# A change to a kernel

A Trainium2 kernel in Tile. Each change is traced through the code before it is run; then its result is given, and at the end why.

## The inputs

From the reference program:

~~~python
D_MODEL = 1024
BATCH = 1
SEQ = 512
DEPTH = 1
D_RNN = 1344
RNN_BLOCKS = 16
RNN_BLOCK_W = D_RNN // RNN_BLOCKS
RNN_CONV_W = 4
LRU_C = 8.0
N_HEADS = 16
N_KV = 4
HEAD_DIM = 64
GROUP = N_HEADS // N_KV
CMP_LEN = 32
CMP_STRIDE = 16
CMP_HIDDEN = 128
SEL_LEN = 64
N_SELECT = 16
WINDOW = 512
Q_BLOCK = 64
D_FF = 3 * D_MODEL
FFN_CONV_W = 3
EPS = 1e-6
NEG = -1e30
FORCE = 1e6
kernel_name = 'hybrid_rglru_nsa_convffn'
_drawn_inputs = setup_inputs
def setup_inputs(seed: int = 0) -> dict:
    key = jax.random.key(seed)
    k = jax.random.split(key, 28)
    def nrm(kk, shape, scale):
        return jax.random.normal(kk, shape, jnp.float32) * scale
    d, hd = D_MODEL, HEAD_DIM
    n_in = 2 * D_RNN + N_HEADS * hd + 6 * N_KV * hd + 3 * N_HEADS + 2 * d
    u = jax.random.uniform(k[9], (D_RNN,), jnp.float32, 0.9, 0.999)
    sg = u ** (1.0 / LRU_C)
    lam = jnp.log(sg) - jnp.log1p(-sg)
    return {
        'x': nrm(k[0], (BATCH, SEQ, d), 1.0),
        'norm1_g': 1.0 + nrm(k[1], (d,), 0.02),
        'w_in': nrm(k[2], (d, n_in), d ** -0.5),
        'rnn_conv_w': nrm(k[3], (RNN_CONV_W, D_RNN), RNN_CONV_W ** -0.5),
        'rnn_conv_b': nrm(k[4], (D_RNN,), 0.02),
        'rg_w_a': nrm(k[5], (RNN_BLOCKS, RNN_BLOCK_W, RNN_BLOCK_W), RNN_BLOCK_W ** -0.5),
        'rg_b_a': nrm(k[6], (D_RNN,), 0.02),
        'rg_w_x': nrm(k[7], (RNN_BLOCKS, RNN_BLOCK_W, RNN_BLOCK_W), RNN_BLOCK_W ** -0.5),
        'rg_b_x': nrm(k[8], (D_RNN,), 0.02),
        'lru_lambda': lam,
        'w_rnn_out': nrm(k[10], (D_RNN, d), D_RNN ** -0.5),
        'q_norm_g': 1.0 + nrm(k[11], (hd,), 0.02),
        'k_cmp_norm_g': 1.0 + nrm(k[12], (hd,), 0.02),
        'k_slc_norm_g': 1.0 + nrm(k[13], (hd,), 0.02),
        'k_win_norm_g': 1.0 + nrm(k[14], (hd,), 0.02),
        'cmp_pe_k': nrm(k[15], (CMP_LEN, hd), 0.1),
        'cmp_w1_k': nrm(k[16], (CMP_LEN * hd, CMP_HIDDEN), (CMP_LEN * hd) ** -0.5),
        'cmp_w2_k': nrm(k[17], (CMP_HIDDEN, hd), CMP_HIDDEN ** -0.5),
        'cmp_pe_v': nrm(k[18], (CMP_LEN, hd), 0.1),
        'cmp_w1_v': nrm(k[19], (CMP_LEN * hd, CMP_HIDDEN), (CMP_LEN * hd) ** -0.5),
        'cmp_w2_v': nrm(k[20], (CMP_HIDDEN, hd), CMP_HIDDEN ** -0.5),
        'w_attn_out': nrm(k[21], (N_HEADS * hd, d), (N_HEADS * hd) ** -0.5),
        'w_out': nrm(k[22], (d, d), d ** -0.5),
        'norm2_g': 1.0 + nrm(k[23], (d,), 0.02),
        'w_up': nrm(k[24], (d, 2 * D_FF), d ** -0.5),
        'ffn_conv_w': nrm(k[25], (FFN_CONV_W, 2 * D_FF), FFN_CONV_W ** -0.5),
        'ffn_conv_b': nrm(k[26], (2 * D_FF,), 0.02),
        'w_down': nrm(k[27], (D_FF, d), D_FF ** -0.5),
    }
def setup_inputs(seed=0):
    import zlib
    import numpy as np
    out = dict(_drawn_inputs(seed))
    spreads = {}
    factors = {'norm1_g': 6.662,
     'rg_b_a': 24.75,
     'rg_b_x': 8.0,
     'q_norm_g': 8.0,
     'k_cmp_norm_g': 50.155,
     'k_slc_norm_g': 8.0,
     'k_win_norm_g': 8.0,
     'cmp_pe_k': 8.0,
     'cmp_pe_v': 27.536,
     'norm2_g': 15.532,
     'ffn_conv_b': 15.375,
     'rnn_conv_b': 3.635}
    for name, (base, spread) in spreads.items():
        noise = np.random.default_rng([zlib.crc32(name.encode()), seed]).standard_normal(out[name].shape)
        drawn = base * np.exp(spread * noise) if base else spread * noise
        out[name] = jnp.asarray(drawn.astype(out[name].dtype))
    for name, factor in factors.items():
        out[name] = (out[name] * factor).astype(out[name].dtype)
    return out
~~~

## The kernel

This version passes the check below. Parts that the changes do not touch are left out, as marked.

~~~python
from contextlib import ExitStack
import numpy as np
import concourse.bass as bass
import concourse.tile as tile
from concourse import mybir
F32 = mybir.dt.float32
F32R = mybir.dt.float32r
I32 = mybir.dt.int32
AF = mybir.ActivationFunctionType
ALU = mybir.AluOpType
AX = mybir.AxisListType
PSUM = bass.MemoryType.PSUM
S = 512
D = 1024
D_RNN = 1344
D_FF = 3072
CH = 126
NCH = 11
NEG = -8e30
EPS = 1e-6
KO = D // 128
FC = D_FF // 128
P_G1, P_G2, P_KS, P_KW, P_KC, P_QG = 0, 8, 16, 17, 18, 19
P_CW, P_CB, P_BA, P_BX, P_LAM = 20, 64, 75, 86, 97
P_FW, P_FB = 108, 252
NP_ = 300
C_ID, C_ONE, C_MASK, C_CM, C_C01, C_BO, C_RM = 0, 128, 256, 768, 896, 1024, 1026
NC_ = 1030
def weight_plan():
    p = [("kc", 0, 1024), ("kc", 1, 1024), ("vc", 0, 1024), ("vc", 1, 1024)]
    p += [("w1k", 0, 1024), ("w1k", 1, 1024), ("ks", 0, 1024), ("kw", 0, 1024)]
    p += [("w1v", 0, 1024), ("w1v", 1, 1024), ("q", 0, 1024), ("q", 1, 1024), ("w2", 0, 192)]
    p += [("v0", 0, 912), ("v0", 1, 912), ("v0", 2, 608)]
    p += [("q", 2, 1024), ("q", 3, 1024), ("mga", 0, 1024), ("mga", 1, 1024)]
    p += [("ks", 1, 1024), ("kw", 1, 1024), ("v1", 0, 1024), ("v1", 1, 1024)]
    p += [("q", c, 1024) for c in range(4, 8)]
    p += [("mga", c, 1024) for c in range(2, 8)]
    p += [("ao", c, 1024) for c in range(8)]
    for b in range(3):
        for t in range(2 * b, min(2 * b + 2, 6)):
            for c in range(2 * t, min(2 * t + 2, NCH)):
                p.append(("rx", c, 1024))
            p.append(("rg", t, 1024 if t < 5 else 256))
        if b:
            p += [("rgate", c, 1024) for c in range(4 * b - 4, 4 * b)]
    p += [("rgate", c, 1024) for c in range(8, NCH)]
    for m in range(8):
        p += [("mgr", m, 1024), ("ro", 2 * m, 768), ("ro", 2 * m + 1, 640)]
    p += [("wo", c, 1024) for c in range(8)]
    for j in range(FC):
        p += [("up", j, 1024), ("up", FC + j, 1024)]
    p += [("dn", c, 1024) for c in range(24)]
    return p
PLAN = weight_plan()
WIDX = {(n, c): i for i, (n, c, _) in enumerate(PLAN)}
class Kern:
    def __init__(self, tc, nc, a, out, dbg=None):
        self.tc, self.nc, self.a, self.out = tc, nc, a, out
        self.dbg = dbg or {}
        self.wpos = 0
        self.wready = {}
    def _wprep(self, i):
        nc = self.nc
        name, c, n = PLAN[i]
        raw = self.wp.tile([128, 1024], F32, name="wraw", bufs=2)
        nc.sync.dma_start(raw[:, :n], self.a["w"][i, :, :n])
        hi = self.wp.tile([128, 1024], F32R, name="whi", bufs=3)
        lo = self.wp.tile([128, 1024], F32R, name="wlo", bufs=3)
        nc.scalar.copy(hi[:, :n], raw[:, :n])
        nc.vector.tensor_sub(lo[:, :n], raw[:, :n], hi[:, :n].bitcast(F32))
        self.wready[(name, c)] = (hi, lo)
    def w(self, name, c, ahead=1):
        i = WIDX[(name, c)]
        while self.wpos <= min(i + ahead, len(PLAN) - 1):
            self._wprep(self.wpos)
            self.wpos += 1
        return self.wready.pop((name, c))
    def mm3(self, ps, wt, cols, rhs, first, last):
        nc = self.nc
        wh, wl = wt
        xh, xl = rhs
        nc.tensor.matmul(ps, wh[:, cols], xh, start=first, stop=False)
        nc.tensor.matmul(ps, wh[:, cols], xl, start=False, stop=False)
        nc.tensor.matmul(ps, wl[:, cols], xh, start=False, stop=last)
    def proj(self, name, c, ps=None):
        wt = self.w(name, c)
        if ps is None:
            ps = self.ps.tile([128, S], F32, name="mm", bufs=self.mmb)
        for k in range(KO):
            self.mm3(ps, wt, slice(128 * k, 128 * k + 128), (self.xh[:, k], self.xl[:, k]), k == 0, k == KO - 1)
        return ps
    def split(self, hi, lo, src):
        self.nc.scalar.copy(hi, src)
        self.nc.vector.tensor_sub(lo, src, hi.bitcast(F32))
    def rsqrt(self, y, m, t):
        v = self.nc.vector
        v.tensor_scalar(y.bitcast(I32), m.bitcast(I32), -0.5, 1597463007.0, op0=ALU.mult, op1=ALU.add)
        for _ in range(3):
            v.tensor_mul(t, y, y)
            v.scalar_tensor_tensor(t, t, -0.5, m, ALU.mult, ALU.mult)
            v.scalar_tensor_tensor(y, t, 1.5, y, ALU.add, ALU.mult)
    def norm_in(self, k, x, gcol):
        nc = self.nc
        g = self.pp[:, gcol + k:gcol + k + 1]
        nc.scalar.activation(self.xh[:, k], x, AF.Copy, scale=g)
        nc.vector.scalar_tensor_tensor(self.xl[:, k], x, g, self.xh[:, k].bitcast(F32), ALU.mult, ALU.subtract)
    def norm_sq(self, k, x, msp, pool):
        nc = self.nc
        sq = pool.tile([128, S], F32, name="sq", bufs=2)
        sqh = pool.tile([128, S], F32R, name="sqh", bufs=2)
        sql = pool.tile([128, S], F32R, name="sql", bufs=2)
        nc.scalar.activation(sq, x, AF.Square)
        self.split(sqh, sql, sq)
        nc.tensor.matmul(msp, self.ones, sqh, start=(k == 0), stop=False)
        nc.tensor.matmul(msp, self.ones, sql, start=False, stop=(k == KO - 1))
    def norm_fin(self, msp, pool):
        nc = self.nc
        m = pool.tile([128, S], F32, name="sq", bufs=2)
        t = pool.tile([128, S], F32, name="sqt", bufs=1)
        nc.vector.tensor_scalar(m, msp, 1.0 / D, EPS, op0=ALU.mult, op1=ALU.add)
        self.rsqrt(self.rstd, m, t)
    def build(self):
        tc, nc, a = self.tc, self.nc, self.a
        tp = lambda name, **kw: tc.tile_pool(name=name, bufs=1, reuse_waits="tile", **kw)
        L = ExitStack()
        with L:
            self.cst = L.enter_context(tp("cst"))
            self.wp = L.enter_context(tp("wp"))
            xp = L.enter_context(tp("xp"))
            self.pp = self.cst.tile([128, NP_], F32, name="pp")
            self.cc = self.cst.tile([128, NC_], F32, name="cc")
            self.ones = self.cst.tile([128, 128], F32R, name="ones")
            self.rstd = self.cst.tile([128, S], F32, name="rstd")
            self.rstdt = self.cst.tile([128, 4], F32, name="rstdt")
# ... lines 135 to 138 left out
            self.xh = xp.tile([128, KO, S], F32R, name="xh")
            self.xl = xp.tile([128, KO, S], F32R, name="xl")
            R = ExitStack()
            with R:
                R2 = ExitStack()
                with R2:
                    with tp("psA", space=PSUM) as self.ps:
                        self.mmb = 2
                        with tp("at") as self.at:
                            with tp("ea1", side="right") as self.ea:
                                self.norm1()
                            with tp("ea2", side="right") as self.ea:
                                self.before_heads()
                            mgp = R.enter_context(tp("mgp", side="right"))
                            self.mga = mgp.tile([128, KO, S], F32, name="mga")
                            otp = R2.enter_context(tp("otp", side="right"))
                            self.ot = otp.tile([128, KO, S], F32, name="ot")
                            self.heads()
                    PB = ExitStack()
                    self.ps = PB.enter_context(tp("psB", space=PSUM))
                    self.mmb = 7
                    with tp("otl", side="right") as otl:
                        self.attn_out(otl)
                with tp("hgp", side="right") as hgp:
                    self.hgh = hgp.tile([128, NCH, S], F32R, name="hgh")
                    self.hgl = hgp.tile([128, NCH, S], F32R, name="hgl")
                    with tp("rnn") as self.rn:
                        self.rnn()
                    mdp = L.enter_context(tp("mdp"))
                    self.xn = mdp.tile([128, KO, S], F32, name="xn")
                    with tp("mrg") as self.mr:
                        self.mh = self.mr.tile([128, KO, S], F32R, name="mh")
                        self.ml = self.mr.tile([128, KO, S], F32R, name="ml")
                        self.merge()
                        self.w_out()
            with tp("ff") as self.ff:
                self.ffn()
            PB.close()
    def norm1(self):
        nc, a, at = self.nc, self.a, self.ea
        x = at.tile([128, KO, S], F32, name="x")
        msp = self.ps.tile([128, S], F32, name="misc")
        with self.tc.high_priority():
            for k in range(KO):
                nc.sync.dma_start(x[:, k], a["x"][:, k])
            for k in range(KO):
                self.norm_in(k, x[:, k], P_G1)
        for k in range(KO):
            self.norm_sq(k, x[:, k], msp, at)
        self.norm_fin(msp, at)
        pt = self.ps.tile([128, S], F32, name="T", bufs=2)
        for t in range(4):
            nc.tensor.transpose(pt[:, 128 * t:128 * t + 128], self.rstd[:, 128 * t:128 * t + 128], self.ident)
        nc.vector.tensor_copy(self.rstdt, pt.rearrange("p (t c) -> p t c", t=4)[:, :, 0])
        self.rstd2t = self.cst.tile([128, 4], F32, name="rstd2t")
        nc.vector.tensor_mul(self.rstd2t, self.rstdt, self.rstdt)
        nc.vector.tensor_scalar(self.rstd2t, self.rstd2t, 1.0 / 64, None, op0=ALU.mult)
    def before_heads(self):
        nc, at = self.nc, self.at
        self.gkq = self.cst.tile([128, 3], F32, name="gkq")
        nc.vector.tensor_scalar(self.gkq, self.pp[:, P_KS:P_KS + 3], self.pp[:, P_QG:P_QG + 1], None, op0=ALU.mult)
        self.G = at.tile([128, 4, 48], F32, name="G")
        self.kfull, self.kraw, self.qs, self.rq, self.V = {}, {}, {}, {}, {}
        self.compress_in("k")
        self.compress_in("v")
        self.compress_hid("k")
        self.k_pair(0)
        self.k_fin(0)
        self.k_fin(1)
        self.compress_hid("v")
        self.q_proj(0)
        self.q_proj(1)
        self.q_norm(0)
        self.compress_out()
        self.v_pair(0)
    def heads(self):
        fills = {0: [("q", 2)], 1: [("q", 3), ("qn", 1)], 2: [("mga", 0)], 3: [("mga", 1)],
                 4: [("k", 1), ("kf", 2)], 5: [("v", 1)], 6: [("q", 4)], 7: [("q", 5), ("qn", 2)],
                 8: [("kf", 3), ("q", 6)], 9: [("q", 7), ("qn", 3)],
                 10: [("mga", 2)], 11: [("mga", 3)], 12: [("mga", 4)], 13: [("mga", 5)],
                 14: [("mga", 6)], 15: [("mga", 7)]}
        for h in range(16):
            if h % 4 == 0:
                self.cmp_kv(h // 4)
            self.head(h, lambda h=h: [self.fill(*f) for f in fills[h]])
    def fill(self, kind, c):
        nc = self.nc
        if kind == "q":
            self.q_proj(c)
        elif kind == "qn":
            self.q_norm(c)
        elif kind == "k":
            self.k_pair(c)
        elif kind == "kf":
            self.k_fin(c)
        elif kind == "v":
            self.v_pair(c)
        else:
            ps = self.proj("mga", c)
            nc.vector.tensor_mul(self.mga[:, c], ps, self.rstd)
    def compress_in(self, kind):
        nc, at = self.nc, self.ea
        f = at.tile([128, 4, 8, 35], F32, name="cf", bufs=1)
        nc.sync.dma_start(f[:, :, :, 32:35], self.a["pe" + kind])
        for c in range(2):
            ps = self.proj(kind + "c", c)
            pv = ps.rearrange("p (q m s) -> p s m q", q=32, m=8, s=2)
            rv = self.rstd.rearrange("p (q m s) -> p s m q", q=32, m=8, s=2)
            for g in range(2):
# ... lines 248 to 251 left out
        ch = at.tile([128, 2, 4, 8, 35], F32R, name="ch" + kind, tag="ch", bufs=2)
# ... lines 253 to 256 left out
    def compress_hid(self, kind):
        nc, at = self.nc, self.ea
        ch = getattr(self, "ch" + kind)
        ps = self.ps.tile([128, 2, 4, 34], F32, name="mm", bufs=self.mmb)
# ... lines 261 to 270 left out
        t = at.tile([128, 4, 34], F32, name="ct", bufs=2)
        nc.scalar.copy(t, ps[:, 1])
        nc.vector.tensor_add(t, t, ps[:, 0])
        b = at.tile([128, 1], F32, name="cb", bufs=2)
        nc.vector.tensor_copy(b, t[:, 0, 32:33])
        hid = at.tile([128, 4, 32], F32, name="hid" + kind)
        nc.scalar.activation(hid, t[:, :, 0:32], AF.Gelu_apprx_tanh, bias=b)
        setattr(self, "hid" + kind, hid)
    def compress_out(self):
        nc, at, keep = self.nc, self.ea, self.at
        w2h, w2l = self.w("w2", 0)
        hk = at.tile([128, 2, 128], F32R, name="hk")
        self.split(hk[:, 0], hk[:, 1], self.hidk.rearrange("p g i -> p (g i)"))
        ps = self.ps.tile([128, 128], F32, name="mm", bufs=self.mmb)
        self.mm3(ps, (w2h, w2l), slice(0, 128), (hk[:, 0], hk[:, 1]), True, True)
        kc = at.tile([128, 128], F32, name="kcn")
        k2 = at.tile([128, 128], F32, name="kc2")
        y = at.tile([128, 128], F32, name="kcy")
        t = at.tile([128, 128], F32, name="kct")
        nc.scalar.copy(kc, ps)
        nc.scalar.activation(k2, ps, AF.Square)
        ms = self.ps.tile([128, 128], F32, name="T", bufs=2)
        nc.tensor.matmul(ms, self.cc[:, C_ONE:C_ONE + 128], k2, start=True, stop=True)
        nc.vector.tensor_scalar(k2, ms, 1.0 / 128, EPS, op0=ALU.mult, op1=ALU.add)
        self.rsqrt(y, k2, t)
        nc.vector.scalar_tensor_tensor(kc, kc, self.gkq[:, 2:3], y, ALU.mult, ALU.mult)
        self.kcs = keep.tile([128, 4, 2, 32], F32R, name="kcs")
        kv = kc.rearrange("p (g i) -> p g i", g=4)
        self.split(self.kcs[:, :, 0], self.kcs[:, :, 1], kv)
        hv = at.tile([128, 4, 4, 32], F32R, name="hv")
        hvl = at.tile([128, 4, 4, 32], F32R, name="hvl")
        for r in range(4):
            nc.scalar.copy(hv[:, :, r], self.hidv)
            nc.vector.tensor_sub(hvl[:, :, r], self.hidv, hv[:, :, r].bitcast(F32))
        self.vc2 = []
        for g in range(4):
            ps = self.ps.tile([128, 64], F32, name="mm", bufs=self.mmb)
            lh = hv[:, g].rearrange("p r i -> p (r i)")
            ll = hvl[:, g].rearrange("p r i -> p (r i)")
            nc.tensor.matmul(ps, lh, w2h[:, 128:192], start=True, stop=False)
            nc.tensor.matmul(ps, lh, w2l[:, 128:192], start=False, stop=False)
            nc.tensor.matmul(ps, ll, w2h[:, 128:192], start=False, stop=True)
            v2 = keep.tile([128, 2, 64], F32R, name=f"vc2{g}")
            self.split(v2[:, 0], v2[:, 1], ps)
            self.vc2.append(v2)
    def head_ms(self, ps, tag):
        nc, at = self.nc, self.at
        sq = at.tile([128, S], F32, name="hsq", bufs=1)
        nc.scalar.activation(sq, ps, AF.Square)
        ms = self.ps.tile([128, 4, 2], F32, name="misc")
        for t in range(4):
            nc.tensor.matmul(ms[:, t], sq[:, 128 * t:128 * t + 128], self.cc[:, C_BO:C_BO + 2], start=True, stop=True)
        return ms
    def head_rms(self, dst, msb, n, post):
        nc, at = self.nc, self.at
        bc = lambda t: t.rearrange("p (t o) -> p t o", o=1).to_broadcast([128, 4, n])
        y = at.tile([128, 4, n], F32, name="rmy", bufs=2)
        t = at.tile([128, 4, n], F32, name="rmt", bufs=2)
        nc.vector.tensor_tensor(msb, msb, bc(self.rstd2t), ALU.mult)
        nc.vector.tensor_scalar(msb, msb, EPS, None, op0=ALU.add)
        self.rsqrt(y, msb, t)
        nc.vector.scalar_tensor_tensor(dst, y, post, bc(self.rstdt), ALU.mult, ALU.mult)
    def k_pair(self, p):
        nc, at = self.nc, self.at
        raws = []
        msb = at.tile([128, 4, 4], F32, name="kms", bufs=2)
        for x, name in enumerate(("ks", "kw")):
            ps = self.proj(name, p)
            raw = at.tile([128, S], F32, name="kraw", bufs=2)
            ms = self.head_ms(ps, "k")
            nc.scalar.copy(raw, ps)
            nc.vector.tensor_copy(msb[:, :, 2 * x:2 * x + 2], ms)
            raws.append(raw)
        rk = at.tile([128, 4, 4], F32, name="rk", bufs=2)
        self.head_rms(rk, msb, 4, 1.0)
        for x in range(2):
            pb = self.ps.tile([128, S], F32, name="T", bufs=2)
            for t in range(4):
                e = at.tile([128, 2, 64], F32, name="rke", bufs=2)
                nc.vector.tensor_copy(e, rk[:, t, 2 * x:2 * x + 2].rearrange("p (g o) -> p g o", o=1).to_broadcast([128, 2, 64]))
                nc.tensor.transpose(pb[:, 128 * t:128 * t + 128], e.rearrange("p g o -> p (g o)"), self.ident)
            nc.vector.scalar_tensor_tensor(raws[x], raws[x], self.gkq[:, x:x + 1], pb, ALU.mult, ALU.mult)
        self.kraw[p] = raws
    def k_fin(self, g):
        nc, at = self.nc, self.at
        kh = at.tile([128, 2, S], F32R, name="kh", bufs=2)
        kl = at.tile([128, 2, S], F32R, name="kl", bufs=2)
        self.kfull[g] = (kh, kl)
        i = slice(64 * (g % 2), 64 * (g % 2) + 64)
        o = slice(64 - i.start, 128 - i.start)
        for x, raw in enumerate(self.kraw[g // 2]):
            nc.scalar.copy(kh[i, x], raw[i])
            nc.vector.tensor_sub(kl[i, x], raw[i], kh[i, x].bitcast(F32))
            nc.scalar.copy(kh[o, x], kh[i, x].bitcast(F32))
            nc.vector.tensor_copy(kl[o, x], kl[i, x].bitcast(F32))
    def q_proj(self, c):
        nc, at = self.nc, self.at
        ps = self.proj("q", c)
        ms = self.head_ms(ps, "q")
        if c % 2 == 0:
            self.qms = at.tile([128, 4, 4], F32, name="qms", bufs=2)
        nc.vector.tensor_copy(self.qms[:, :, 2 * (c % 2):2 * (c % 2) + 2], ms)
        for g in range(2):
            q = at.tile([128, S], F32R, name="qs", bufs=6)
# ... lines 375 to 379 left out
    def q_norm(self, g):
        rq = self.at.tile([128, 4, 4], F32, name="rq", bufs=2)
        self.head_rms(rq, self.qms, 4, 0.125)
        self.rq[g] = rq
    def v_pair(self, p):
        nc, at = self.nc, self.at
        n, kk = (304, 3) if p == 0 else (256, 4)
        ws = [self.w(f"v{p}", j, ahead=0) for j in range(-(-KO // kk))]
        for t in range(4):
            ps = self.ps.tile([128, n], F32, name="mm", bufs=self.mmb)
            for k in range(KO):
                wh, wl = ws[k // kk]
                col = slice(n * (k % kk), n * (k % kk) + n)
                tok = slice(128 * t, 128 * t + 128)
                nc.tensor.matmul(ps, self.xh[:, k, tok], wh[:, col], start=(k == 0), stop=False)
                nc.tensor.matmul(ps, self.xh[:, k, tok], wl[:, col], start=False, stop=False)
                nc.tensor.matmul(ps, self.xl[:, k, tok], wh[:, col], start=False, stop=(k == KO - 1))
            rs = self.rstdt[:, t:t + 1]
            v = at.tile([128, 4, 128], F32R, name="v", bufs=8)
            pv = ps[:, 0:256].rearrange("p (a d) -> p a d", a=4)
            nc.scalar.activation(v[:, :, 0:64], pv, AF.Copy, scale=rs)
            nc.vector.scalar_tensor_tensor(v[:, :, 64:128], pv, rs, v[:, :, 0:64].bitcast(F32), ALU.mult, ALU.subtract)
            self.V[(p, t)] = v
            if p == 0:
                nc.scalar.activation(self.G[:, t], ps[:, 256:304], AF.Sigmoid, scale=rs)
    def cmp_kv(self, g):
        nc, at = self.nc, self.at
        s = at.tile([128, 4, 4, 32], F32, name="cs", bufs=1)
        lo = at.tile([128, 4, 4, 32], F32, name="cl", bufs=1)
        cm = self.cc[:, C_CM:C_CM + 128].rearrange("p (o t i) -> p o t i", o=1, t=4)
        c01 = self.cc[:, C_C01:C_C01 + 128].rearrange("p (t i) -> p t i", t=4)
        for r2 in range(2):
            ps = self.ps.tile([128, 2, 4, 64], F32, name="S", bufs=2)
            for r in range(2):
                q = self.qs[4 * g + 2 * r2 + r]
                for t in range(4):
                    nc.tensor.matmul(ps[:, r, t], q[:, 128 * t:128 * t + 128],
                                     self.kcs[:, g].rearrange("p s i -> p (s i)"), start=True, stop=True)
            hh = slice(2 * r2, 2 * r2 + 2)
            nc.vector.tensor_copy(lo[:, hh], ps[:, :, :, 32:64])
            for r in range(2):
                nc.vector.tensor_tensor(s[:, 2 * r2 + r], ps[:, r, :, 0:32], lo[:, 2 * r2 + r], ALU.add)
        for r in range(4):
            nc.vector.tensor_tensor(s[:, r], s[:, r], cm[:, 0], ALU.add)
        s3 = s.rearrange("p r t i -> p (r t) i")
        l3 = lo.rearrange("p r t i -> p (r t) i")
        m = at.tile([128, 16], F32, name="cmx", bufs=2)
        nc.vector.tensor_reduce(m, s3, axis=AX.X, op=ALU.max)
        b16 = lambda t: t.rearrange("p (a o) -> p a o", o=1).to_broadcast([128, 16, 32])
        rqt = at.tile([128, 4, 4], F32, name="rqt", bufs=2)
        nc.vector.tensor_copy(rqt, self.rq[g].rearrange("p t r -> p r t"))
        nc.vector.tensor_tensor(s3, s3, b16(m), ALU.subtract)
        nc.vector.tensor_tensor(s3, s3, b16(rqt.rearrange("p r t -> p (r t)")), ALU.mult)
        nc.scalar.activation(s3, s3, AF.Exp)
        sm = at.tile([128, 16], F32, name="csm", bufs=2)
        nc.vector.tensor_reduce(sm, s3, axis=AX.X, op=ALU.add)
        nc.vector.reciprocal(sm, sm)
        gv = self.G.rearrange("p t (h x) -> p x h t", x=3)[:, 0, 4 * g:4 * g + 4]
        sm3 = sm.rearrange("p (r t) -> p r t", r=4)
        nc.vector.tensor_tensor(sm3, sm3, gv, ALU.mult)
        for r in range(4):
            nc.vector.tensor_tensor(s[:, r], s[:, r], c01, ALU.mult)
        p = at.tile([128, 4, 4, 32], F32, name="cl", bufs=1)
        nc.vector.tensor_tensor(p.rearrange("p t r i -> p r t i"), s,
                                sm.rearrange("p (r t o) -> p r t o", r=4, o=1).to_broadcast([128, 4, 4, 32]), ALU.mult)
        T = self.ps.tile([128, S], F32, name="T", bufs=2)
        for t in range(4):
            nc.tensor.transpose(T[:, 128 * t:128 * t + 128], p[:, t].rearrange("p r i -> p (r i)"), self.ident)
        ph = at.tile([128, S], F32R, name="cph", bufs=1)
        pl = at.tile([128, S], F32R, name="cpl", bufs=1)
        self.split(ph, pl, T)
        self.pc = (ph, pl)
        rm = self.cc[:, C_RM:C_RM + 4].rearrange("p (r o) -> p r o", o=1).to_broadcast([128, 4, 64])
        self.vcp = at.tile([128, 4, 128], F32R, name="vcp", bufs=1)
        for k in range(2):
            nc.vector.tensor_tensor(self.vcp[:, :, 64 * k:64 * k + 64],
                                    self.vc2[g][:, k:k + 1].bitcast(F32).to_broadcast([128, 4, 64]), rm, ALU.mult)
    def head(self, h, fill):
        nc, at = self.nc, self.at
        g, p = h // 4, h // 8
        q = self.qs[h]
        kh, kl = self.kfull[g]
        mx = at.tile([128, 2, 4], F32, name="mx", bufs=2)
        sm = at.tile([128, 2, 4], F32, name="sm", bufs=2)
        bs = at.tile([128, 2, 4], F32, name="bs", bufs=2)
        s = {}
        for i in range(4):
            n = 128 * (i + 1)
            for x in range(2):
                s[i, x] = at.tile([128, n], F32, name=f"s{i}", bufs=3)
            qt = q[:, 128 * i:128 * i + 128]
            mask = self.cc[:, C_MASK + 384 - 128 * i:C_MASK + 512]
            for xs in ([slice(0, 2)] if i < 2 else [slice(0, 1), slice(1, 2)]):
                w = xs.stop - xs.start
                ps = self.ps.tile([128, w, n], F32, name="S", bufs=2)
                nc.tensor.matmul(ps, qt, kh[:, xs, 0:n], start=True, stop=False)
                nc.tensor.matmul(ps, qt, kl[:, xs, 0:n], start=False, stop=True)
                for x in range(xs.start, xs.stop):
                    nc.vector.tensor_tensor_reduce(s[i, x], ps[:, x - xs.start], mask, 1.0, -3e38, ALU.add, ALU.max,
                                                   mx[:, x, i:i + 1])
        rq = self.rq[g][:, :, h % 4:h % 4 + 1]
        for x in range(2):
            nc.vector.scalar_tensor_tensor(bs[:, x], mx[:, x], -1.0, rq.rearrange("p t o -> p (t o)"), ALU.mult, ALU.mult)
        for i in range(4):
            for x in range(2):
                nc.scalar.activation(s[i, x], s[i, x], AF.Exp, bias=bs[:, x, i:i + 1], scale=rq[:, i],
                                     accum_out=sm[:, x, i:i + 1])
        nc.vector.reciprocal(sm, sm)
        gv = self.G.rearrange("p t (h x) -> p h x t", x=3)[:, h, 1:3]
        nc.vector.tensor_tensor(sm, sm, gv, ALU.mult)
        for i in range(4):
            for x in range(2):
                nc.vector.tensor_scalar(s[i, x], s[i, x], sm[:, x, i:i + 1], None, op0=ALU.mult)
        fill()
        O = self.ps.tile([128, S], F32, name="O", bufs=1)
        first = [True]
        def pv(lhsT, rhs, q0, last=False):
            for n, r in enumerate(rhs):
                nc.tensor.matmul(O[:, q0:S], lhsT, r, start=first[0], stop=(last and n == 1))
                first[0] = False
        pv(self.vcp[:, h % 4], self.pc, 0)
        banks = [[(0, 0)], [(0, 1), (0, 3)], [(1, 0)], [(1, 1), (1, 3)], [(0, 2), (1, 2)]]
        for bi, bank in enumerate(banks):
            T = self.ps.tile([128, S], F32, name="T", bufs=2)
            off = 0
            for x, j in bank:
                for i in range(j, 4):
                    nc.tensor.transpose(T[:, off:off + 128], s[i, x][:, 128 * j:128 * j + 128], self.ident)
                    off += 128
            th = at.tile([128, S], F32R, name="pth", bufs=4)
            tl = at.tile([128, S], F32R, name="ptl", bufs=4)
            self.split(th, tl, T)
            off = 0
            for x, j in bank:
                n = S - 128 * j
                pv(self.V[(p, j)][:, 2 * x + g % 2], (th[:, off:off + n], tl[:, off:off + n]), 128 * j,
                   last=(bi == 4 and x == 1))
                off += n
        o = slice(64 * (h % 2), 64 * (h % 2) + 64)
        t = at.tile([128, S], F32, name="ol", bufs=1)
        nc.scalar.copy(t[0:64], O[64:128])
        nc.vector.tensor_tensor(self.ot[o, h // 2], O[0:64], t[0:64], ALU.add)
    def attn_out(self, otl):
        nc = self.nc
        oh = otl.tile([128, KO, S], F32R, name="oh")
        ol = otl.tile([128, KO, S], F32R, name="ol")
        for k in range(KO):
            self.split(oh[:, k], ol[:, k], self.ot[:, k])
        for k in range(KO):
            nc.scalar.activation(self.mga[:, k], self.mga[:, k], AF.Sigmoid)
        for m in range(8):
            wt = self.w("ao", m)
            ps = self.ps.tile([128, S], F32, name="mm", bufs=self.mmb)
            for k in range(KO):
                self.mm3(ps, wt, slice(128 * k, 128 * k + 128), (oh[:, k], ol[:, k]), k == 0, k == KO - 1)
            nc.vector.tensor_mul(self.mga[:, m], ps, self.mga[:, m])
    def lru_c8(self):
        nc, rn = self.nc, self.rn
        lam = self.pp[:, P_LAM:P_LAM + NCH]
        c8 = rn.tile([128, NCH], F32, name="c8")
        t = rn.tile([128, NCH], F32, name="lt")
        y = rn.tile([128, NCH], F32, name="ly")
        s = rn.tile([128, NCH], F32, name="ls")
        v = nc.vector
        v.tensor_scalar(t, lam, -1.0, None, op0=ALU.mult)
        v.tensor_tensor(t, t, lam, ALU.max)
        nc.scalar.activation(y, t, AF.Exp, scale=-1.0)
        v.tensor_scalar(t, y, 2.0, None, op0=ALU.add)
        v.reciprocal(t, t)
        v.tensor_mul(s, y, t)
        v.tensor_mul(t, s, s)
        v.tensor_scalar(y, t, 2.0 / 19, 2.0 / 17, op0=ALU.mult, op1=ALU.add)
        for n in range(15, 0, -2):
            v.tensor_mul(y, y, t)
            v.tensor_scalar(y, y, 2.0 / n, None, op0=ALU.add)
        v.tensor_mul(y, y, s)
        v.tensor_scalar(t, lam, 0.0, None, op0=ALU.min)
        v.tensor_sub(t, t, y)
        v.tensor_scalar(c8, t, 8.0, None, op0=ALU.mult)
        return c8
    def rnn(self):
        nc, rn = self.nc, self.rn
        pc = lambda base, c: self.pp[:, base + c:base + c + 1]
        c8 = self.lru_c8()
        hs = {}
        def rx(c):
            ps = self.proj("rx", c)
            u = rn.tile([128, S + 3], F32, name="u", bufs=2)
            nc.gpsimd.memset(u[:, 0:3], 0.0)
            nc.vector.tensor_mul(u[:, 3:], ps, self.rstd)
            xc = rn.tile([128, S], F32, name="xc", bufs=4)
            nc.scalar.activation(xc, u[:, 3:], AF.Identity, bias=pc(P_CB, c), scale=pc(P_CW, 3 * NCH + c))
            for j in range(3):
                nc.vector.scalar_tensor_tensor(xc, u[:, j:j + S], pc(P_CW, j * NCH + c), xc, ALU.mult, ALU.add)
            xch = rn.tile([128, S], F32R, name="xch", bufs=3)
            xcl = rn.tile([128, S], F32R, name="xcl", bufs=3)
            self.split(xch, xcl, xc)
            return xc, xch, xcl
        def gates(t, xs):
            wt = self.w("rg", t)
            n = len(xs)
            res = []
            for o in range(n):
                c = 2 * t + o
                pss = []
                for gi in range(2):
                    ps = self.ps.tile([128, S], F32, name="mm", bufs=self.mmb)
                    for i in range(n):
                        b = (gi * n + o) * n + i
                        self.mm3(ps, wt, slice(128 * b, 128 * b + 128), xs[i][1:], i == 0, i == n - 1)
                    pss.append(ps)
                r = rn.tile([128, S], F32, name="r", bufs=6)
                iv = rn.tile([128, S], F32, name="iv", bufs=6)
                nc.scalar.activation(r, pss[0], AF.Sigmoid, bias=pc(P_BA, c))
                nc.scalar.activation(iv, pss[1], AF.Sigmoid, bias=pc(P_BX, c))
                nc.vector.tensor_mul(iv, iv, xs[o][0])
                res.append((c, r, iv))
            return res
        def scan(batch):
            av, tm = {}, {}
            for c, r, iv in batch:
                av[c] = rn.tile([128, S], F32, name="a", bufs=4)
                nc.scalar.activation(av[c], r, AF.Exp, scale=c8[:, c:c + 1])
                nc.scalar.activation(r, r, AF.Tanh, scale=c8[:, c:c + 1])
                tm[c] = rn.tile([128, S], F32, name="tm", bufs=4)
                nc.vector.tensor_mul(tm[c], av[c], av[c])
                nc.vector.scalar_tensor_tensor(tm[c], tm[c], 1.0, r, ALU.add, ALU.mult)
            for c, r, iv in batch:
                nc.scalar.activation(tm[c], tm[c], AF.Sqrt, scale=-1.0)
                nc.vector.tensor_mul(iv, iv, tm[c])
                nc.vector.tensor_tensor_scan(tm[c], av[c], iv, 0.0, ALU.mult, ALU.add)
                hs[c] = tm[c]
        def rgate(cs):
            gs = {}
            for c in cs:
                ps = self.proj("rgate", c)
                gs[c] = rn.tile([128, S], F32, name="g", bufs=2)
                nc.vector.tensor_mul(gs[c], ps, self.rstd)
                nc.scalar.activation(gs[c], gs[c], AF.Gelu_apprx_tanh)
                nc.vector.tensor_mul(gs[c], gs[c], hs[c])
                self.split(self.hgh[:, c], self.hgl[:, c], gs[c])
        for b in range(3):
            batch = []
            for t in range(2 * b, min(2 * b + 2, 6)):
                xs = [rx(c) for c in range(2 * t, min(2 * t + 2, NCH))]
                batch += gates(t, xs)
            if b:
                rgate(range(4 * b - 4, 4 * b))
            scan(batch)
        rgate(range(8, NCH))
    def merge(self):
        nc, mr = self.nc, self.mr
        for m in range(8):
            pg = self.proj("mgr", m)
            ws = [self.w("ro", 2 * m), self.w("ro", 2 * m + 1)]
            sg = mr.tile([128, S], F32, name="sg", bufs=3)
            nc.vector.tensor_mul(sg, pg, self.rstd)
            nc.scalar.activation(sg, sg, AF.Sigmoid)
            ps = self.ps.tile([128, S], F32, name="mm", bufs=self.mmb)
            for c in range(NCH):
                kk = c % 6
                self.mm3(ps, ws[c // 6], slice(128 * kk, 128 * kk + 128), (self.hgh[:, c], self.hgl[:, c]),
                         c == 0, c == NCH - 1)
            nc.vector.tensor_mul(sg, ps, sg)
            nc.vector.tensor_add(sg, sg, self.mga[:, m])
            self.split(self.mh[:, m], self.ml[:, m], sg)
    def w_out(self):
        nc, mr = self.nc, self.mr
        msp = self.ps.tile([128, S], F32, name="misc")
        for m in range(8):
            wt = self.w("wo", m)
            ps = self.ps.tile([128, S], F32, name="mm", bufs=self.mmb)
            for k in range(KO):
                self.mm3(ps, wt, slice(128 * k, 128 * k + 128), (self.mh[:, k], self.ml[:, k]), k == 0, k == KO - 1)
            xr = mr.tile([128, S], F32, name="xr", bufs=2)
# ... lines 655 to 661 left out
    def ffn(self):
        nc, ff = self.nc, self.ff
        fh = ff.tile([128, FC, S], F32R, name="fh")
        fl = ff.tile([128, FC, S], F32R, name="fl")
        pc = lambda base, c: self.pp[:, base + c:base + c + 1]
        nu = 2 * FC
        def up(c):
            ps = self.proj("up", c)
            u = ff.tile([128, S + 2], F32, name="u", bufs=2)
            nc.gpsimd.memset(u[:, 0:2], 0.0)
            nc.vector.tensor_mul(u[:, 2:], ps, self.rstd)
            y = ff.tile([128, S], F32, name="y", bufs=4)
            nc.scalar.activation(y, u[:, 2:], AF.Identity, bias=pc(P_FB, c), scale=pc(P_FW, 2 * nu + c))
            for j in range(2):
                nc.vector.scalar_tensor_tensor(y, u[:, j:j + S], pc(P_FW, j * nu + c), y, ALU.mult, ALU.add)
            return y
# ... lines 678 to 683 left out
        for m in range(8):
            ps = self.ps.tile([128, S], F32, name="mm", bufs=self.mmb)
# ... lines 686 to 690 left out
            o = ff.tile([128, S], F32, name="y", bufs=4)
            nc.vector.tensor_add(o, ps, self.xn[:, m])
            nc.sync.dma_start(self.out[:, m], o)
def lay_out(i):
# ... lines 695 to 702 left out
    def kmaj(w):
        return w.reshape(-1, 128, w.shape[1]).transpose(1, 0, 2)
    chans = [slice(CH * c, min(CH * c + CH, D_RNN)) for c in range(NCH)]
    def pad_cols(w):
        z = np.zeros((w.shape[0], 128), f)
        z[:, :w.shape[1]] = w
        return z
# ... lines 710 to 712 left out
    def gate_block(w, co, ci):
        z = np.zeros((128, 128), f)
        for n in range(16):
            a0, a1 = max(84 * n, chans[ci].start), min(84 * n + 84, chans[ci].stop)
            b0, b1 = max(84 * n, chans[co].start), min(84 * n + 84, chans[co].stop)
            if a0 < a1 and b0 < b1:
                z[a0 - chans[ci].start:a1 - chans[ci].start, b0 - chans[co].start:b1 - chans[co].start] = \
                    w[n, a0 - 84 * n:a1 - 84 * n, b0 - 84 * n:b1 - 84 * n]
        return z
    W = np.zeros((len(PLAN), 128, 1024), f)
# ... lines 723 to 725 left out
        elif n in ("q", "kc", "vc", "ks", "kw", "mgr", "mga"):
# ... lines 727 to 733 left out
        elif n in ("w1k", "w1v"):
# ... lines 735 to 757 left out
    for col, n in ((P_KS, "k_slc_norm_g"), (P_KW, "k_win_norm_g"), (P_KC, "k_cmp_norm_g"), (P_QG, "q_norm_g")):
        pp[:, col] = np.tile(np.asarray(i[n]), 2)
# ... lines 760 to 784 left out
    def pe_pad(pe):
        p = np.asarray(pe).reshape(2, 8, 2, 64).transpose(2, 3, 1, 0).reshape(128, 1, 8, 2)
        z = np.zeros((128, 4, 8, 3), f)
        z[..., :2] = p
        return z
# ... lines 790 to 793 left out
def kernel(**inputs):
# ... lines 795 to 798 left out
    aps = {k: nc.dram_tensor("in_" + k, v.shape, mybir.dt.from_np(v.dtype), kind="ExternalInput").ap()
           for k, v in arrays.items()}
    out = nc.dram_tensor("out_0", (128, KO, S), F32, kind="ExternalOutput").ap()
# ... lines 802 to 807 left out
~~~

## The check

Each version is built for the chip and then run in the instruction-level simulator with its race detector on. The run must end, and the outputs must be finite and agree with the reference within bounds. A version can fail by a data race, a semaphore race, a deadlock, NaN or inf, wrong values, a read of memory that it has not written, or a refusal by the build. The simulator fills memory that was never written with NaN and refuses most reads of bytes that still belong to an earlier tile. Tile gives a tile its slot at its first write; tiles of one tag take their slots in the order in which the code first writes them, while other ready work may be reordered; a deadlock over slots is found when the kernel is built. The race detector takes semaphore waits and drains, with what follows from them, as order. Queue order serves between TensorE's matmuls and transposes, except in the row-tile case below; on another engine it does not order a compute instruction's write after an earlier compute instruction's read, whatever the distance. It also counts as data races, when nothing orders them, two engines on one PSUM bank and 32-partition quadrant, reads included; two matmuls from different row tiles of one tiling mode into one bank and quadrant; and two Pool instructions in which different Q7 cores both read or both write the same 16 partitions, the cores being counted from each operand's start partition. A wait on an engine's compute instruction covers its earlier compute instructions. Most reads of SBUF or PSUM bytes last written under another tensor's name are refused, padding included.

## Change 1, to the kernel above

~~~diff
--- before.py
+++ after.py
@@ -26,24 +26,28 @@
 NP_ = 300
 C_ID, C_ONE, C_MASK, C_CM, C_C01, C_BO, C_RM = 0, 128, 256, 768, 896, 1024, 1026
 NC_ = 1030
+FILLS = {0: [("q", 2)], 1: [("q", 3), ("qn", 1)], 2: [("q", 4)], 3: [("k", 1)], 4: [("q", 5), ("qn", 2), ("kf", 2)],
+         5: [("v", 1)], 6: [("kf", 3), ("q", 6)], 7: [("mga", 0)], 8: [("q", 7), ("qn", 3)]}
+FILLS.update({h: [("mga", h - 8)] for h in range(9, 16)})
+RNN_STEPS = [("rx", 0), ("rx", 1), ("rx", 2), ("rg", 0), ("rx", 3), ("rx", 4), ("rg", 1), ("scan", 0),
+             ("rx", 5), ("rgate", 0), ("rx", 6), ("rg", 2), ("rgate", 1), ("rx", 7), ("rgate", 2), ("rx", 8), ("rg", 3),
+             ("scan", 1), ("rgate", 3), ("rx", 9), ("rgate", 4), ("rx", 10), ("rg", 4), ("rgate", 5), ("rg", 5),
+             ("scan", 2), ("rgate", 6), ("rgate", 7), ("rgate", 8), ("rgate", 9), ("rgate", 10)]
 def weight_plan():
     p = [("kc", 0, 1024), ("kc", 1, 1024), ("vc", 0, 1024), ("vc", 1, 1024)]
     p += [("w1k", 0, 1024), ("w1k", 1, 1024), ("ks", 0, 1024), ("kw", 0, 1024)]
     p += [("w1v", 0, 1024), ("w1v", 1, 1024), ("q", 0, 1024), ("q", 1, 1024), ("w2", 0, 192)]
     p += [("v0", 0, 912), ("v0", 1, 912), ("v0", 2, 608)]
-    p += [("q", 2, 1024), ("q", 3, 1024), ("mga", 0, 1024), ("mga", 1, 1024)]
-    p += [("ks", 1, 1024), ("kw", 1, 1024), ("v1", 0, 1024), ("v1", 1, 1024)]
-    p += [("q", c, 1024) for c in range(4, 8)]
-    p += [("mga", c, 1024) for c in range(2, 8)]
+    for h in range(16):
+        for k, c in FILLS[h]:
+            if k == "k":
+                p += [("ks", c, 1024), ("kw", c, 1024)]
+            elif k == "v":
+                p += [("v1", 0, 1024), ("v1", 1, 1024)]
+            elif k in ("q", "mga"):
+                p.append((k, c, 1024))
     p += [("ao", c, 1024) for c in range(8)]
-    for b in range(3):
-        for t in range(2 * b, min(2 * b + 2, 6)):
-            for c in range(2 * t, min(2 * t + 2, NCH)):
-                p.append(("rx", c, 1024))
-            p.append(("rg", t, 1024 if t < 5 else 256))
-        if b:
-            p += [("rgate", c, 1024) for c in range(4 * b - 4, 4 * b)]
-    p += [("rgate", c, 1024) for c in range(8, NCH)]
+    p += [(k, c, 256 if (k, c) == ("rg", 5) else 1024) for k, c in RNN_STEPS if k != "scan"]
     for m in range(8):
         p += [("mgr", m, 1024), ("ro", 2 * m, 768), ("ro", 2 * m + 1, 640)]
     p += [("wo", c, 1024) for c in range(8)]
@@ -142,17 +146,19 @@
             with R:
                 R2 = ExitStack()
                 with R2:
-                    with tp("psA", space=PSUM) as self.ps:
-                        self.mmb = 2
-                        with tp("at") as self.at:
+                    with tp("at") as self.at:
+                        with tp("psE", space=PSUM) as self.ps:
+                            self.mmb = 5
                             with tp("ea1", side="right") as self.ea:
                                 self.norm1()
                             with tp("ea2", side="right") as self.ea:
                                 self.before_heads()
-                            mgp = R.enter_context(tp("mgp", side="right"))
-                            self.mga = mgp.tile([128, KO, S], F32, name="mga")
-                            otp = R2.enter_context(tp("otp", side="right"))
-                            self.ot = otp.tile([128, KO, S], F32, name="ot")
+                        mgp = R.enter_context(tp("mgp", side="right"))
+                        self.mga = mgp.tile([128, KO, S], F32, name="mga")
+                        otp = R2.enter_context(tp("otp", side="right"))
+                        self.ot = otp.tile([128, KO, S], F32, name="ot")
+                        with tp("psA", space=PSUM) as self.ps:
+                            self.mmb = 2
                             self.heads()
                     PB = ExitStack()
                     self.ps = PB.enter_context(tp("psB", space=PSUM))
@@ -212,15 +218,19 @@
         self.compress_out()
         self.v_pair(0)
     def heads(self):
-        fills = {0: [("q", 2)], 1: [("q", 3), ("qn", 1)], 2: [("mga", 0)], 3: [("mga", 1)],
-                 4: [("k", 1), ("kf", 2)], 5: [("v", 1)], 6: [("q", 4)], 7: [("q", 5), ("qn", 2)],
-                 8: [("kf", 3), ("q", 6)], 9: [("q", 7), ("qn", 3)],
-                 10: [("mga", 2)], 11: [("mga", 3)], 12: [("mga", 4)], 13: [("mga", 5)],
-                 14: [("mga", 6)], 15: [("mga", 7)]}
+        fills = FILLS
         for h in range(16):
+            if h == 0:
+                st = self.scores(0)
+            nx = None
+            if h + 1 < 16:
+                nx = self.scores(h + 1)
             if h % 4 == 0:
                 self.cmp_kv(h // 4)
-            self.head(h, lambda h=h: [self.fill(*f) for f in fills[h]])
+            for f in fills[h]:
+                self.fill(*f)
+            self.attend(h, st)
+            st = nx
     def fill(self, kind, c):
         nc = self.nc
         if kind == "q":
@@ -317,7 +327,7 @@
         nc, at = self.nc, self.at
         sq = at.tile([128, S], F32, name="hsq", bufs=1)
         nc.scalar.activation(sq, ps, AF.Square)
-        ms = self.ps.tile([128, 4, 2], F32, name="misc")
+        ms = self.ps.tile([128, 4, 2], F32, name="T", bufs=2)
         for t in range(4):
             nc.tensor.matmul(ms[:, t], sq[:, 128 * t:128 * t + 128], self.cc[:, C_BO:C_BO + 2], start=True, stop=True)
         return ms
@@ -420,7 +430,7 @@
             for r in range(2):
                 nc.vector.tensor_tensor(s[:, 2 * r2 + r], ps[:, r, :, 0:32], lo[:, 2 * r2 + r], ALU.add)
         for r in range(4):
-            nc.vector.tensor_tensor(s[:, r], s[:, r], cm[:, 0], ALU.add)
+            nc.gpsimd.tensor_tensor(s[:, r], s[:, r], cm[:, 0], ALU.add)
         s3 = s.rearrange("p r t i -> p (r t) i")
         l3 = lo.rearrange("p r t i -> p (r t) i")
         m = at.tile([128, 16], F32, name="cmx", bufs=2)
@@ -428,8 +438,8 @@
         b16 = lambda t: t.rearrange("p (a o) -> p a o", o=1).to_broadcast([128, 16, 32])
         rqt = at.tile([128, 4, 4], F32, name="rqt", bufs=2)
         nc.vector.tensor_copy(rqt, self.rq[g].rearrange("p t r -> p r t"))
-        nc.vector.tensor_tensor(s3, s3, b16(m), ALU.subtract)
-        nc.vector.tensor_tensor(s3, s3, b16(rqt.rearrange("p r t -> p (r t)")), ALU.mult)
+        nc.gpsimd.tensor_tensor(s3, s3, b16(m), ALU.subtract)
+        nc.gpsimd.tensor_tensor(s3, s3, b16(rqt.rearrange("p r t -> p (r t)")), ALU.mult)
         nc.scalar.activation(s3, s3, AF.Exp)
         sm = at.tile([128, 16], F32, name="csm", bufs=2)
         nc.vector.tensor_reduce(sm, s3, axis=AX.X, op=ALU.add)
@@ -438,7 +448,7 @@
         sm3 = sm.rearrange("p (r t) -> p r t", r=4)
         nc.vector.tensor_tensor(sm3, sm3, gv, ALU.mult)
         for r in range(4):
-            nc.vector.tensor_tensor(s[:, r], s[:, r], c01, ALU.mult)
+            nc.gpsimd.tensor_tensor(s[:, r], s[:, r], c01, ALU.mult)
         p = at.tile([128, 4, 4, 32], F32, name="cl", bufs=1)
         nc.vector.tensor_tensor(p.rearrange("p t r i -> p r t i"), s,
                                 sm.rearrange("p (r t o) -> p r t o", r=4, o=1).to_broadcast([128, 4, 4, 32]), ALU.mult)
@@ -454,7 +464,7 @@
         for k in range(2):
             nc.vector.tensor_tensor(self.vcp[:, :, 64 * k:64 * k + 64],
                                     self.vc2[g][:, k:k + 1].bitcast(F32).to_broadcast([128, 4, 64]), rm, ALU.mult)
-    def head(self, h, fill):
+    def scores(self, h):
         nc, at = self.nc, self.at
         g, p = h // 4, h // 8
         q = self.qs[h]
@@ -489,15 +499,17 @@
         nc.vector.tensor_tensor(sm, sm, gv, ALU.mult)
         for i in range(4):
             for x in range(2):
-                nc.vector.tensor_scalar(s[i, x], s[i, x], sm[:, x, i:i + 1], None, op0=ALU.mult)
-        fill()
-        O = self.ps.tile([128, S], F32, name="O", bufs=1)
+                nc.any.tensor_scalar(s[i, x], s[i, x], sm[:, x, i:i + 1], None, op0=ALU.mult)
+        return s
+    def attend(self, h, s):
+        nc, at = self.nc, self.at
+        g, p = h // 4, h // 8
+        O = self.ps.tile([128, S], F32, name="O", bufs=2)
         first = [True]
         def pv(lhsT, rhs, q0, last=False):
             for n, r in enumerate(rhs):
                 nc.tensor.matmul(O[:, q0:S], lhsT, r, start=first[0], stop=(last and n == 1))
                 first[0] = False
-        pv(self.vcp[:, h % 4], self.pc, 0)
         banks = [[(0, 0)], [(0, 1), (0, 3)], [(1, 0)], [(1, 1), (1, 3)], [(0, 2), (1, 2)]]
         for bi, bank in enumerate(banks):
             T = self.ps.tile([128, S], F32, name="T", bufs=2)
@@ -512,9 +524,9 @@
             off = 0
             for x, j in bank:
                 n = S - 128 * j
-                pv(self.V[(p, j)][:, 2 * x + g % 2], (th[:, off:off + n], tl[:, off:off + n]), 128 * j,
-                   last=(bi == 4 and x == 1))
+                pv(self.V[(p, j)][:, 2 * x + g % 2], (th[:, off:off + n], tl[:, off:off + n]), 128 * j)
                 off += n
+        pv(self.vcp[:, h % 4], self.pc, 0, last=True)
         o = slice(64 * (h % 2), 64 * (h % 2) + 64)
         t = at.tile([128, S], F32, name="ol", bufs=1)
         nc.scalar.copy(t[0:64], O[64:128])
@@ -561,18 +573,18 @@
         nc, rn = self.nc, self.rn
         pc = lambda base, c: self.pp[:, base + c:base + c + 1]
         c8 = self.lru_c8()
-        hs = {}
+        hs, hc = {}, {}
         def rx(c):
             ps = self.proj("rx", c)
             u = rn.tile([128, S + 3], F32, name="u", bufs=2)
             nc.gpsimd.memset(u[:, 0:3], 0.0)
             nc.vector.tensor_mul(u[:, 3:], ps, self.rstd)
-            xc = rn.tile([128, S], F32, name="xc", bufs=4)
+            xc = rn.tile([128, S], F32, name="xc", bufs=5)
             nc.scalar.activation(xc, u[:, 3:], AF.Identity, bias=pc(P_CB, c), scale=pc(P_CW, 3 * NCH + c))
             for j in range(3):
                 nc.vector.scalar_tensor_tensor(xc, u[:, j:j + S], pc(P_CW, j * NCH + c), xc, ALU.mult, ALU.add)
-            xch = rn.tile([128, S], F32R, name="xch", bufs=3)
-            xcl = rn.tile([128, S], F32R, name="xcl", bufs=3)
+            xch = rn.tile([128, S], F32R, name="xch", bufs=4)
+            xcl = rn.tile([128, S], F32R, name="xcl", bufs=4)
             self.split(xch, xcl, xc)
             return xc, xch, xcl
         def gates(t, xs):
@@ -608,7 +620,7 @@
                 nc.scalar.activation(tm[c], tm[c], AF.Sqrt, scale=-1.0)
                 nc.vector.tensor_mul(iv, iv, tm[c])
                 nc.vector.tensor_tensor_scan(tm[c], av[c], iv, 0.0, ALU.mult, ALU.add)
-                hs[c] = tm[c]
+                hc[c] = tm[c]
         def rgate(cs):
             gs = {}
             for c in cs:
@@ -616,17 +628,19 @@
                 gs[c] = rn.tile([128, S], F32, name="g", bufs=2)
                 nc.vector.tensor_mul(gs[c], ps, self.rstd)
                 nc.scalar.activation(gs[c], gs[c], AF.Gelu_apprx_tanh)
-                nc.vector.tensor_mul(gs[c], gs[c], hs[c])
+                nc.vector.tensor_mul(gs[c], gs[c], hc[c])
                 self.split(self.hgh[:, c], self.hgl[:, c], gs[c])
-        for b in range(3):
-            batch = []
-            for t in range(2 * b, min(2 * b + 2, 6)):
-                xs = [rx(c) for c in range(2 * t, min(2 * t + 2, NCH))]
-                batch += gates(t, xs)
-            if b:
-                rgate(range(4 * b - 4, 4 * b))
-            scan(batch)
-        rgate(range(8, NCH))
+        xs = {}
+        for step in RNN_STEPS:
+            kind, n = step
+            if kind == "rx":
+                xs[n] = rx(n)
+            elif kind == "rg":
+                hs[n] = gates(n, [xs[c] for c in range(2 * n, min(2 * n + 2, NCH))])
+            elif kind == "scan":
+                scan(sum((hs[t] for t in range(2 * n, 2 * n + 2)), []))
+            else:
+                rgate([n])
     def merge(self):
         nc, mr = self.nc, self.mr
         for m in range(8):
~~~

### Trace

1. The diff, in order.
   - `FILLS`, `RNN_STEPS` and `weight_plan`: the weight order now follows the two step lists.
   - `build`: `at` now encloses two PSUM pools, `psE` (mmb 5) and `psA` (mmb 2).
   - `heads`: `scores(h + 1)` is written before `cmp_kv`, the fills and `attend(h)`.
   - `head_ms`: tag `misc` becomes `T`, bufs 2.
   - `cmp_kv`: four kinds of elementwise operation on `s` move to gpsimd.
   - `head` is split into `scores` and `attend`; the scaling goes to `nc.any`; `O` gets bufs 2; the compressed-value `pv` moves last.
   - `rnn`: `xc` 5, `xch`/`xcl` 4, `hs`/`hc` split, steps driven by `RNN_STEPS`.

2. Weight plan. `w` prepares entries up to `i + ahead` and pops by name, so use should follow the plan. At h=0 the fill is `q 2`, at h=1 `q 3`, at h=2 `q 4`, at h=3 `ks 1, kw 1`, at h=4 `q 5`, at h=5 `v1 0, v1 1`, at h=6 `q 6`, at h=7 `mga 0`, at h=8 `q 7`, then `mga 1..7`. The plan appends exactly these; `qn` and `kf` take no weight. All eight `q` chunks and all eight `mga` chunks appear once. The RNN entries come from the same list that `rnn` walks. Use and plan agree.

3. PSUM banks. `psE`: mm 5, misc 1 (`msp` in `norm1`), T 2, which is 8. `S` and `O` are not written there by printed code. `psA`: mm 2, S 2, T 2, O 2, again 8, since `head_ms` no longer needs misc. The largest S tile is [128, 2, 256] or [128, 1, 512] F32, 2048 bytes, one bank. `psB` stays 7 + 1. Space holds. The right-side stack also nests: `ea1` and `ea2` close before `mgp` and `otp` open.

4. Inputs to the early scores. `scores(4)` runs at h=3 and reads `qs[4]` (from `q 2`, h=0), `rq[1]` (h=1) and `kfull[1]`. `scores(8)` at h=7 reads `q 4` (h=2), `rq[2]` (h=4) and `kfull[2]` (h=4). `scores(12)` at h=11 reads `q 6` (h=6), `rq[3]` (h=8) and `kfull[3]` (h=6). Does `kf 2` at h=4 take a `kh` slot that is still needed? Its slot is group 0's, last read in `scores(3)` at h=2. `kf 3` at h=6 takes group 1's, last read by `scores(7)` earlier in that same trip. The `qs` tag has 6 slots: `q 3` at h=1 reuses heads 0 and 1, whose readers (`scores` and `cmp_kv(0)`) come earlier. Everything is written before its read.

5. Slots of the score tiles. The unchanged line is `s[i, x] = at.tile([128, n], F32, name=f"s{i}", bufs=3)`. Each head makes two tiles per tag `s0`..`s3`. In the first trip:
   - `scores(0)` takes slots 0 and 1 of `s0`, and likewise of `s1`, `s2`, `s3`.
   - `scores(1)` writes `s[0, 0]` into slot 2. Its `s[0, 1]` is the fourth tile of the tag and needs head 0's `s[0, 0]` or `s[0, 1]` released.
   - The last readers of those are the transposes in `attend(0)`.
   Can the scheduler simply write head 1's second tile later? The tile gets its slot at its first write, and other ready work may run first, so the question is whether `attend(0)` can reach its transposes without it.

6. PSUM tag `S` while that wait stands. `scores(1)` makes six S tiles: one for i=0, one for i=1, two each for i=2 and i=3. The i=0 tile holds both x; `tensor_tensor_reduce` for x=0 finishes, and the one for x=1 writes `s[0, 1]`, which has no slot. So this S bank is not released. The i=1 tile is the same with tag `s1`: x=0 gets slot 2, x=1 has none. Both S banks are then held, and the i=2 tiles cannot begin.

7. What stands between that and `attend(0)`? At h=0, `cmp_kv(0)` is written after `scores(1)`. Its first lines make `ps = self.ps.tile([128, 2, 4, 64], F32, name="S", bufs=2)`. Tiles of one tag are first written in code order, so these S tiles follow all six of `scores(1)`, and both banks are held anyway. Hence `lo`, `s`, the exponentials and `p` of `cmp_kv(0)` cannot be computed.

8. Could `attend(0)` pass `cmp_kv(0)`? Moving `pv(self.vcp[:, h % 4], self.pc, 0, last=True)` to the end removes the operand dependence of the first matmuls on `pc`. The `T` tag restores it: `cmp_kv(0)` makes `T = self.ps.tile([128, S], F32, name="T", bufs=2)` and first writes it by transposing `p`. The T tiles of `attend(0)` come later in code order, as do those of `head_ms` in the `q 2` fill. None may be first written before the T tile of `cmp_kv(0)`. There are two T banks, but the order within the tag blocks even a free one.

9. The cycle is therefore closed: transposes of head 0's `s[0, 0]` wait for the T tile of `cmp_kv(0)`; that waits for `p`, hence for an S bank; that waits for the reduce of head 1's `s[0, 1]`; that waits for head 0's `s0` slot, which only those transposes release. No engine choice or reordering breaks it. The previous code wrote `cmp_kv` before the head's scores, and no other head's scores stood between a head's scores and its transposes.

10. Other trips. At h=1 no `cmp_kv` intervenes; the fills use mm and T, depend on no S tile, and let `attend(1)` free the slots. The trips h=4, 8 and 12 repeat the cycle.

11. Remaining places. The gpsimd operations have SBUF operands only (`s`, `cm`, `m`, `rqt`, `c01`), legal for that engine. In `attend` the first `pv` is bank (0, 0) with j=0, so `start` covers all 512 columns and the later accumulations are sound. In `rnn`, `scan 1` needs four `tm` tiles while `tm[3]` is still read by the later `rgate 3`; that gate depends on mm, weights and `hc[3]`, already made, so it can run ahead. `scan 2` needs a third slot, given by `rgate 6`, by the same reasoning. The left-out part of `q_proj` does not bear on the cycle.

12. Weighing. The only fault found is the slot cycle among `s0`, `S` and `T` in the first trip of `heads`. It is met on every schedule and found when the slots are assigned, before any value exists. The forecast is a deadlock found at build.

Verdict before the run: it deadlocks (chance of passing: 4 in 100).

### Result

The version deadlocked.

~~~text
DeadlockException: Deadlock detected!
Tile vcp_1942 (needed by I-1943, InstTensorTensor from kernel.py::465) is waiting for a slot of tag 'vcp' (without tag= or offset=, a tile's tag is its name) of pool 'at' (bufs=1); all of that tag's slots are held by vcp_1101.
Tile s0_992 (needed by I-997, InstCustomDveAnt from kernel.py::488) is waiting for a slot of tag 's0' (without tag= or offset=, a tile's tag is its name) of pool 'at' (bufs=3); all of that tag's slots are held by s0_934, s0_935, s0_991.
Tile S_1007 (needed by I-1008, InstMatmult from kernel.py::485) is waiting for a slot of tag 'S' (without tag= or offset=, a tile's tag is its name) of pool 'psA' (bufs=2); all of that tag's slots are held by S_1000, S_993.
Tile s1_999 (needed by I-1004, InstCustomDveAnt from kernel.py::488) is waiting for a slot of tag 's1' (without tag= or offset=, a tile's tag is its name) of pool 'at' (bufs=3); all of that tag's slots are held by s1_941, s1_942, s1_998.
Tile hsq_1311 (needed by I-1312, InstActivation from kernel.py::329) is waiting for a slot of tag 'hsq' (without tag= or offset=, a tile's tag is its name) of pool 'at' (bufs=1); all of that tag's slots are held by hsq_1141.
Tile mm_1642 (needed by I-1643, InstMatmult from kernel.py::86) is waiting for a slot of tag 'mm' (without tag= or offset=, a tile's tag is its name) of pool 'psA' (bufs=2); all of that tag's slots are held by mm_1286, mm_1471.
Tile whi_1947 (needed by I-1949, InstTensorCopy from kernel.py::73) is waiting for a slot of tag 'whi' (without tag= or offset=, a tile's tag is its name) of pool 'wp' (bufs=3); all of that tag's slots are held by whi_1467, whi_1638, whi_1679.
Tile wraw_2392 (needed by I-2393, InstDMACopy from kernel.py::70) is waiting for a slot of tag 'wraw' (without tag= or offset=, a tile's tag is its name) of pool 'wp' (bufs=2); all of that tag's slots are held by wraw_1945, wraw_2140.
[cut]
~~~

## Trying a fix

Steps 5 to 9 found this: s0_992 waits on s0_934, s0_935 and s0_991, and S_1007 on S_1000 and S_993. A repair must let `cmp_kv` take its S and T banks before `scores(h + 1)`; moving the call mends trips 0, 4, 8 and 12 without more SBUF.

~~~diff
--- before.py
+++ after.py
@@ -223,9 +223,9 @@
             if h == 0:
                 st = self.scores(0)
+            if h % 4 == 0:
+                self.cmp_kv(h // 4)
             nx = None
             if h + 1 < 16:
                 nx = self.scores(h + 1)
-            if h % 4 == 0:
-                self.cmp_kv(h // 4)
             for f in fills[h]:
                 self.fill(*f)
~~~

The next head's scores may still stall with both S banks, but `attend(h)` and the T tiles before it then need no S bank, so its transposes free the `s` slots. In `q 4` at h=2 a `qs` slot waits for `scores(3)`, yet its T tile does not. No space is added. The remaining risk is a hidden fault in the `rnn` order, where `scan 1` needs the later `rgate 3`, or in left-out lines. Chance of passing: 82 in 100.

The patched version passed the check.

The pass confirms the build orders all of `heads` and that `rnn` hid no fault that the check finds; the patched version was not run on a chip. The cause's "A repair must let `cmp_kv`" is false: four slots per `s` tag would also break the cycle in the code, given room. The patch cures the fault. It gives up scoring head h+1 before `cmp_kv` at h=0, 4, 8 and 12, and with `bufs=3` those scores finish only after `attend(h)` frees slots.

## Why change 1 failed

The deciding rule is that a tile takes its slot at its first write, and that tiles of one tag are first written in code order; it comes from the check's description. The kernel before the change had the same `bufs=3`, but each head was transposed before the next was scored, and `cmp_kv` came before the head's scores.

On a chip. The build stops while the instructions are being ordered, so no program exists and nothing reaches a chip.

The trace in hindsight. The cause is the real one. Steps 5 to 9 decided it, and they hold. The message bears out steps 5 and 6; the `T` link of step 8 is not in the printed part and rests on the code. The failing build did not get past the first cycle, so it does not show the repetition of step 10 at h=4, 8 and 12, which rests on the code. The pass of the patched version supports steps 2, 3, 4 and 11 on plan order, banks, early inputs and the RNN slots. Nothing decisive rested on left-out lines.

To carry over. When one iteration's producer is moved ahead of the previous iteration's consumer, count the slots of every tag live across both. If they fall short, follow what the half-finished producer holds, PSUM banks included, to any work written between it and the releasing consumer.
